# A change to a kernel

A Trainium2 kernel in raw Bass. Each change is traced through the code before it is run; then its result is given, and at the end why.

## The inputs

From the reference program:

~~~python
D_MODEL = 1024
BATCH = 1
SEQ = 512
DEPTH = 1
MEM_LEN = 256
ATTN_HEADS = 16
ATTN_KV_HEADS = 4
HEAD_DIM = 64
WINDOW = 128
BLOCK = 128
SSD_EXPAND = 2
D_INNER = SSD_EXPAND * D_MODEL
SSD_HEAD_DIM = 64
SSD_HEADS = D_INNER // SSD_HEAD_DIM
SSD_GROUPS = 8
D_STATE = 128
CONV_K = 5
CHUNK = 128
X_HEADS = 4
X_HEAD_DIM = 128
D_FF = 4 * D_MODEL
EPS = 1e-6
Q_W = ATTN_HEADS * HEAD_DIM
KV_W = ATTN_KV_HEADS * HEAD_DIM
BC_W = SSD_GROUPS * D_STATE
XBC_W = D_INNER + 2 * BC_W
DT_W = 2 * SSD_HEADS
GATE_W = 2 * D_MODEL
OFF_K = Q_W
OFF_V = OFF_K + KV_W
OFF_Z = OFF_V + KV_W
OFF_XBC = OFF_Z + D_INNER
OFF_DT = OFF_XBC + XBC_W
OFF_GATE = OFF_DT + DT_W
D_IN_PROJ = OFF_GATE + GATE_W
CHUNK_2 = 64
ROPE_THETA = 10000.0
A_HEADS = 8
A_DK = 64
A_DV = 64
CONV_K_2 = 4
B_HEADS = 8
B_KV_HEADS = 2
B_HD = 64
IDX_HEADS = 8
IDX_HD = 64
TOPK_MAX = 256
N_GROUPS = 4
EXPERTS_PER_GROUP = 4
N_EXPERTS = N_GROUPS * EXPERTS_PER_GROUP
TOPK_IN_GROUP = 2
D_EXPERT = 256
A_QK_W = A_HEADS * A_DK
def setup_inputs(seed=0):
    out = dict(first_inputs(seed))
    for name, value in second_inputs(seed + 1).items():
        if name != "x":
            out[name + "_2"] = value
    return out
def setup_inputs(seed=0):
    import zlib
    import numpy as np
    out = dict(_drawn_inputs(seed))
    spreads = {}
    factors = {'attn_sink': 7.432,
     'conv_b': 2.708,
     'd_skip': 3.666,
     'norm_cross': 5.583,
     'norm_mem': 5.48,
     'b_gate_2': 5.098,
     'a_norm_g_2': 3.445,
     'b_router_group_2': 27.217,
     'b_router_expert_2': 12.046,
     'final_norm_g_2': 8.0,
     'norm_ffn': 3.907,
     'norm2_g_2': 3.138}
    for name, (base, spread) in spreads.items():
        noise = np.random.default_rng([zlib.crc32(name.encode()), seed]).standard_normal(out[name].shape)
        drawn = base * np.exp(spread * noise) if base else spread * noise
        out[name] = jnp.asarray(drawn.astype(out[name].dtype))
    for name, factor in factors.items():
        out[name] = (out[name] * factor).astype(out[name].dtype)
    return out
~~~

## The kernel

This version passes the check below. Parts that the changes do not touch are left out, as marked.

~~~python
from contextlib import ExitStack
import numpy as np
import concourse.bass as bass
from concourse import mybir
ALU = mybir.AluOpType
ACT = mybir.ActivationFunctionType
F32 = mybir.dt.float32
I32 = mybir.dt.int32
F32R = mybir.dt.float32r
AX = mybir.AxisListType
P = 128
T = 512
NT = T // P
D = 1024
DC = D // P
BANK = 512
EPS = 1e-6
# ... lines 18 to 35 left out
BH, BKV = 8, 2
# ... lines 37 to 39 left out
EXPERTS, EG, DE = 16, 4, 256
# ... lines 41 to 56 left out
class Core:
    def __init__(self, nc, ctx):
        self.nc, self.ctx = nc, ctx
        self.ps = ctx.enter_context(nc.psum_tensor("ps", [P, 8, BANK], F32))
        self.ring = ctx.enter_context(nc.sbuf_tensor("ring", [P, 2, 4096], F32))
# ... lines 62 to 101 left out
        for at in (hi_at, lo_at):
# ... lines 103 to 114 left out
    def take(self, *shape):
        n = int(np.prod(shape))
        assert self.top + n <= self.arena_size, (self.top, n)
        v = self.arena[:, self.top:self.top + n]
        self.top += n
        if len(shape) == 2:
            v = v.rearrange("p (a b) -> p a b", a=shape[0])
        elif len(shape) == 3:
            v = v.rearrange("p (a b c) -> p a b c", a=shape[0], b=shape[1])
        elif len(shape) == 4:
            v = v.rearrange("p (a b c d) -> p a b c d", a=shape[0], b=shape[1], c=shape[2])
        return v
# ... lines 127 to 150 left out
class Signal:
    def __init__(self, sem, base):
        self.sem, self.base = sem, base
    def at(self, n):
        return self.sem, self.base + n
class Beside:
    def __init__(self, steps, costs=None, at=None, **engines):
        self.steps, self.engines, self.at = steps, engines, at
# ... lines 159 to 171 left out
class Project:
    SLOT = 2048
    RAW = 4
    def __init__(self, core, jobs, repeat=1, start=None, params=None, lead=None, beside=None, between_loads=None,
                 banks=4, rests="dve"):
        self.BANKS, self.rests = banks, rests
        self.core, self.repeat, self.pair, self.start = core, repeat, core.weights, start
# ... lines 179 to 183 left out
        count = {"act": 0, "dve": 0}
# ... lines 185 to 205 left out
        self.count, self.chunks, self.follows = count, chunks, follows
# ... lines 207 to 231 left out
    def raw(self, k):
        par = k % self.RAW
        half = self.core.ring[:, par // 2, :]
        return half[:, (par % 2) * self.SLOT:(par % 2 + 1) * self.SLOT]
    def sync(self, sp):
        core = self.core
# ... lines 238 to 270 left out
        core, n = self.core, self.width(k)
# ... lines 272 to 274 left out
    def split_lo(self, eng, k, r):
        core, n = self.core, self.width(k)
        eng.wait_ge(core.hi_made, self.slot0 + k + 1 + r * self.n)
        eng.tensor_tensor(self.pair.lo[:, self.home(k), 0:n], self.raw(k)[:, 0:n],
                          self.pair.hi[:, self.home(k), 0:n].bitcast(F32), ALU.subtract).then_inc(core.split, 1)
    def wait_needs(self, eng, step, r):
        if step["needs"]:
            for e, c in step["needs"].items():
                if c:
                    eng.wait_ge(self.core.unit_stored[e], self.stored0[e] + c + r * self.count[e])
# ... lines 285 to 314 left out
    def source_lo(self, dve, k, r):
        if k < self.n and self.plan[k]["source"]:
            step = self.plan[k]
            j = step["j"]
            for c in range(j.kc):
                dve.wait_ge(self.core.pair_hi, self.chunk0 + step["chunks"] + c + 1 + r * self.chunks)
                dve.tensor_tensor(j.act.lo[:, c, 0:j.nt], j.source[:, c, 0:j.nt],
                                  j.act.hi[:, c, 0:j.nt].bitcast(F32), ALU.subtract).then_inc(self.core.pair_made, 1)
    def multiply(self, pe, k, r):
        core, nc = self.core, self.core.nc
# ... lines 325 to 331 left out
        for u in range(j.per_slot):
            m = first + u
            bank = m % self.BANKS
            if m >= self.BANKS or self.repeat > 1:
                e, c, f, _ = self.units[m - self.BANKS]
# ... lines 337 to 339 left out
                pe.wait_ge(core.unit_stored[e], self.stored0[e] + c + r * self.count[e])
# ... lines 341 to 362 left out
    def put(self, eng, name, k, r):
        core, step = self.core, self.plan[k]
        j, i, first = step["j"], step["i"], step["first"]
        for u in range(j.per_slot):
            m = first + u
            self.aside(name, eng, self.pieces_before(k, u + 1))
            if j.on == name:
                eng.wait_ge(core.unit_ready, self.unit0 + m + 1 + r * len(self.units))
                if j.with_last:
                    e, c = self.units[m - j.per_slot][:2]
                    eng.wait_ge(core.unit_stored[e], self.stored0[e] + c + r * self.count[e])
# ... lines 374 to 444 left out
def columns_of(w, kc, width, base=0, row0=0):
    view = w.rearrange("(k p) n -> p k n", p=P)
    return lambda i, r: view[:, row0:row0 + kc, base + i * width:base + (i + 1) * width]
class NormedPair:
    def __init__(self, core, src, gain, root, whole, pair, may_write):
        self.core, self.src, self.gain, self.root, self.whole, self.pair = core, src, gain, root, whole, pair
# ... lines 451 to 462 left out
    def vector(self, dve, c):
# ... lines 464 to 466 left out
        if 1 <= c <= DC:
            dve.wait_ge(self.core.pair_hi, self.chunk0 + c)
            dve.tensor_tensor(self.pair.lo[:, c - 1, :], self.whole[:, c - 1, :], self.pair.hi[:, c - 1, :].bitcast(F32),
                              ALU.subtract).then_inc(self.core.pair_made, 1)
class TokenScale:
    def __init__(self, core, src, sq, scale, diag, small):
        self.core, self.src, self.sq, self.scale, self.diag, self.small = core, src, sq, scale, diag, small
        self.n_squares, self.n_summed, self.n_var, self.n_root = core.norm_counts(DC + 1, 2, 2, 1)
    def scalar(self, act):
        squares, summed, var_ready, root_ready = self.core.norm_sems
        v, r, a = self.small
        for c in range(DC):
            act.activation(self.sq[:, c, :], self.src[:, c, :], ACT.Square).then_inc(squares, 1)
        act.wait_ge(var_ready, self.n_var + 1)
        act.activation(r, v, ACT.Sqrt).then_inc(root_ready, 1)
    def tensor(self, pe, step):
        core = self.core
# ... lines 484 to 494 left out
    def vector(self, dve):
        core = self.core
# ... lines 497 to 507 left out
        dve.tensor_scalar(v, core.ps[:, 4, 0:NT], 1.0 / D, EPS, ALU.mult, ALU.add).then_inc(var_ready, 1)
# ... lines 509 to 515 left out
class TokenScaleOfTwo:
    def __init__(self, core, src, sq, moving, scale, diag, one, both, small):
        self.core, self.src, self.sq, self.moving, self.scale, self.diag = core, src, sq, moving, scale, diag
        self.one, self.both, self.small = one, both, small
        self.n_squares, self.n_summed, self.n_var, self.n_root = core.norm_counts(DC, 2, 3, 2)
    def scalar(self, act):
        squares, summed, var_ready, root_ready = self.core.norm_sems
        v, r, a = self.small
        for c in range(DC):
            act.activation(self.sq[:, c, :], self.src[:, c, :], ACT.Square).then_inc(squares, 1)
        for n, root in enumerate((self.one, r)):
            act.wait_ge(var_ready, self.n_var + n + 1)
            act.activation(root, v, ACT.Sqrt).then_inc(root_ready, 1)
    def tensor(self, pe, step):
        core = self.core
# ... lines 531 to 543 left out
    def vector(self, dve):
        core = self.core
# ... lines 546 to 549 left out
        dve.tensor_scalar(v, sums[:, :, 0], 1.0 / D, EPS, ALU.mult, ALU.add).then_inc(var_ready, 1)
# ... lines 551 to 556 left out
        dve.tensor_scalar(v, a, EPS, None, ALU.add).then_inc(var_ready, 1)
# ... lines 558 to 577 left out
def mixer_kernel(nc, IN, out, debug):
    with ExitStack() as ctx:
        core = Core(nc, ctx)
        ps = core.ps
        sem = core.semaphore
        core.norm_sems = [core.semaphore(n) for n in ("squares_ready", "squares_summed", "variance_ready", "root_ready")]
        core.scaled, core.scaled_count = core.semaphore("norm_scaled"), 0
# ... lines 585 to 588 left out
        core.ident = core.take(P)
        core.ones = core.take(P)
        LE, GT, LT, GE = (core.take(P) for _ in range(4))
# ... lines 592 to 595 left out
        pieces, at = [], 0
        for name, n in (("norm_mix", 8), ("norm_cross", 8), ("norm_mem", 8), ("norm_ffn", 8), ("norm_final", 8),
                        ("ssd_norm", 16), ("conv_b", 32), ("conv_w", 160), ("norm1_g_2", 8), ("norm2_g_2", 8),
                        ("b_gate_2", 16), ("conv_w_2", 48), ("final_norm_g_2", 8)):
            flat = IN[name]
            flat = {1: lambda a: a.rearrange("(r c) -> r c", c=P),
# ... lines 602 to 613 left out
        core.top = -(-core.top // 8) * 8
        x_at = core.top
        xT = core.take(DC, T)
# ... lines 617 to 624 left out
        def stage_load():
# ... lines 626 to 645 left out
            def vector(dve):
                dve.memset(rows, 0.0).then_inc(s_prow, 1)
                for c in range(DC // 2):
                    dve.wait_ge(s_turned, c + 1)
                    dve.tensor_copy(xT[:, c, :], ps[:, c, :]).then_inc(s_copied, 1)
# ... lines 651 to 672 left out
        def turn(src, dst, chunks, nt=T):
            base = turns[0]
# ... lines 675 to 680 left out
            def vector(dve):
                for c in range(chunks):
                    dve.wait_ge(s_turned_to, base + c + 1)
# ... lines 684 to 742 left out
        def softplus_vector(dve, part, x, scratch, ready, base):
# ... lines 744 to 748 left out
            elif part == 1:
                dve.wait_ge(ready[1], base + 1)
# ... lines 751 to 771 left out
        def stage_attention():
# ... lines 773 to 792 left out
            U = HEADS * NT
            top, shift, total, den = (core.take(U) for _ in range(4))
# ... lines 795 to 852 left out
            def park_x(sp):
                core.begin(sp, before)
                sp.dma_start(x_parked, xT).then_inc(s_x_parked, 16)
# ... lines 856 to 972 left out
            def scalar(act, u):
                if u == 31:
                    act.wait_ge(softplus_sems[0], 1)
                    act.activation(soft[0], soft[0], ACT.Exp).then_inc(softplus_sems[1], 1)
                if 4 <= u < U + 4:
# ... lines 978 to 983 left out
                    act.activation(pr[:, n % PR, 0:w + 1], s[:, n % S, 0:w + 1], ACT.Exp, bias=shift[:, n:n + 1],
                                   accum_out=total[:, n:n + 1]).then_inc(probs_ready, 1)
# ... lines 986 to 1040 left out
        def softplus(x, u, a, b, ready, base, act_too):
# ... lines 1042 to 1045 left out
            def scalar(act):
                act.wait_ge(r0, base + 1)
                act.activation(u, u, ACT.Exp).then_inc(r1, 1)
            return vector, scalar
        expert_signals, router_signals = [], []
        def stages_ssd(attnT, gate_a):
# ... lines 1052 to 1092 left out
            def decay_vector(dve, step):
# ... lines 1094 to 1107 left out
                if step == 4:
# ... lines 1109 to 1120 left out
                    dve.tensor_tensor(rounded[turn_lo][0:2 * H, :], rounded[turn_lo][0:2 * H, :].bitcast(F32),
                                      rounded[turn_hi][0:2 * H, :].bitcast(F32), ALU.subtract).then_inc(s_a_ready, 1)
            def decay_scalar(act, step):
                if step == 0:
                    act.wait_ge(s_par, 48)
                    act.activation(alog, alog, ACT.Exp).then_inc(s_a, 1)
# ... lines 1127 to 1132 left out
                if step == 2:
                    act.wait_ge(s_sums, 1)
                    flat = lambda t: t.rearrange("p d c h -> p (d c h)")
                    act.activation(flat(into), ps[:, 4, 0:2 * NT * H], ACT.Exp)
                    act.activation(flat(whole), ps[:, 5, 0:2 * NT * H], ACT.Exp)
                    act.activation(flat(wst), ps[:, 6, 0:2 * NT * H], ACT.Exp).then_inc(s_exp, 1)
# ... lines 1139 to 1194 left out
            ss, vv, rr, aa = (core.take(NT) for _ in range(4))
# ... lines 1196 to 1198 left out
            later = dict(zip(
# ... lines 1200 to 1210 left out
            (w_landed0, w_landed1, u_ready, u_copied, z_ready, z_stored, conv_ready, feat_ready, turned,
             tok_ready, xw_ready, st_ready, prev_ready, cb_ready, cb_read, am_ready, diff_ready, ex_ready, m_ready,
             y_ready, y_read, y_done, ss_ready, v_ready, root_ready, y_final, y_turned, y_stored, diag_done, pads_zeroed) = (
                sem(f"ssd_{n}" + (f"_then_expert_{later[n]}" if n in later else "")) for n in (
# ... lines 1215 to 1222 left out
            w_hi, w_split = (sem(f"ssd_{n}_then_expert_{later[n]}") for n in ("weights_hi_made", "weights_split"))
# ... lines 1224 to 1312 left out
            def ssd_tensor(pe):
# ... lines 1314 to 1354 left out
                def front(g, turn_last):
                    for j in range(3):
# ... lines 1357 to 1362 left out
                        mm.then_inc(turned, 1)
# ... lines 1364 to 1415 left out
            def ssd_scalar(act):
                def weights_hi(g, n):
                    src, hi, _ = weights_of(n)
# ... lines 1419 to 1446 left out
                def to_tokens(g):
                    for j in range(3):
                        act.wait_ge(turned, g * 3 + (j + 1))
# ... lines 1450 to 1457 left out
                def decay(g, n):
# ... lines 1459 to 1461 left out
                    act.activation(ex[:, n // 2 % 2, n % 2, :], ps[:, SUMS[n % 2], :], ACT.Exp).then_inc(ex_ready, 1)
# ... lines 1463 to 1473 left out
                def square(g, c):
# ... lines 1475 to 1477 left out
                    act.activation(junk[:, c % 2, :], y[:, c, :], ACT.Square, accum_out=ss[:, c:c + 1]).then_inc(ss_ready, 1)
# ... lines 1479 to 1498 left out
                def root(g):
                    act.wait_ge(v_ready, g + 1)
                    act.activation(rr, vv, ACT.Sqrt).then_inc(root_ready, 1)
# ... lines 1502 to 1542 left out
            def ssd_vector(dve):
                def weights_lo(g, n):
                    src, hi, lo = weights_of(n)
                    dve.wait_ge(w_hi, g * 5 + (n + 1))
                    dve.tensor_tensor(lo, src, hi.bitcast(F32), ALU.subtract).then_inc(w_split, 1)
# ... lines 1548 to 1611 left out
                def norm(g):
                    dve.wait_ge(ss_ready, g * 4 + 4)
                    dve.tensor_scalar(vv, ss, 1.0 / GW, EPS, ALU.mult, ALU.add).then_inc(v_ready, 1)
# ... lines 1615 to 1663 left out
            def unpark(sp):
# ... lines 1665 to 1669 left out
                sp.dma_start(xT, x_parked).then_inc(s_unparked, 16)
# ... lines 1671 to 1693 left out
            flat = hT.rearrange("p c t -> p (c t)")
# ... lines 1695 to 1716 left out
            def mem_scalar(act, step):
                if step == 1:
                    act.wait_ge(s_turned_to, mem_turned + 4)
                    for b in range(4):
                        src = ps[:, 4 + b, :].rearrange("p (c t) -> p c t", c=2)
                        act.activation(memT[:, 2 * b:2 * b + 2, :], src, ACT.Copy)
                        act.activation(mem_sq[:, 2 * b:2 * b + 2, :], src, ACT.Square).then_inc(mem_squares, 1)
                if step == 3:
                    act.wait_ge(mem_var, n_var + 1)
                    act.activation(mem_r, mem_v, ACT.Sqrt).then_inc(mem_root, 1)
            def mem_vector(dve, step):
                if step == 3:
                    dve.wait_ge(mem_summed, n_summed + 1)
                    dve.tensor_scalar(mem_v, ps[:, 4, 0:MEM], 1.0 / D, EPS, ALU.mult, ALU.add).then_inc(mem_var, 1)
# ... lines 1731 to 1760 left out
        def stages_cross(memT):
# ... lines 1762 to 1768 left out
            U = X_HEADS * NT
            shift, total, den = (core.take(U) for _ in range(3))
# ... lines 1771 to 1841 left out
            def scalar(act):
                for u in range(U + 2):
                    if u < U:
# ... lines 1845 to 1847 left out
                        act.activation(pr[:, u % 3, :], ps[:, u % 3, 0:MEM], ACT.Exp, bias=shift[:, u:u + 1],
                                       accum_out=total[:, u:u + 1]).then_inc(probs_ready, 1)
# ... lines 1850 to 1901 left out
        def stages_second():
# ... lines 1903 to 1947 left out
            s_pos, s_inv, s_trig, s_fturned, s_copied2, s_padded = (
                sem(f"sparse_{n}") for n in ("positions_landed", "frequencies_made", "sines_ready", "turned", "copied",
# ... lines 1950 to 1957 left out
            def params(sp):
                core.begin(sp, before)
                sp.dma_start(x_parked, xT).then_inc(s_x_parked, 16)
# ... lines 1961 to 2036 left out
            def conv_vector(dve, n):
# ... lines 2038 to 2061 left out
                if n == 21:
                    dve.drain()
                    dve.tensor_scalar(v, v, EPS, None, ALU.add).then_inc(v_ready, 1)
# ... lines 2065 to 2074 left out
            def conv_scalar(act, n):
                if n == 0:
# ... lines 2077 to 2080 left out
                    act.activation(alog, alog, ACT.Exp).then_inc(s_a, 1)
# ... lines 2082 to 2100 left out
                if 17 <= n < 21:
# ... lines 2102 to 2104 left out
                    act.activation(squares[:, n - 17, :], tok[:, n - 17, 0:2 * AH * AD], ACT.Square).then_inc(sq_ready, 1)
                if n == 21:
                    act.wait_ge(v_ready, 1)
                    act.activation(norm_r[1], norm_r[0], ACT.Sqrt).then_inc(root_ready, 1)
# ... lines 2109 to 2164 left out
            tmp = core.take(2, 8 * 32)
# ... lines 2166 to 2184 left out
            shift, total, den = (core.take(NT, BH) for _ in range(3))
# ... lines 2186 to 2216 left out
            for place, t in enumerate(ORDER):
                table += [("score", t, h) for h in range(IH)]
                cost += [0.3] * IH
                waiting = [n for n, (of, _) in enumerate(batches) if of in ORDER[:place] and n >= probs]
# ... lines 2221 to 2480 left out
            base = r_at + 4 * T
# ... lines 2482 to 2484 left out
            U = core.take(2 * 4 * AD)
# ... lines 2486 to 2542 left out
            X, XT, NTr = ([[ring[:, 4 * i + 2 * par + h] for h in range(2)] for par in range(2)] for i in range(3))
# ... lines 2544 to 2556 left out
            (steps, sums, decays, prods, n_made, n_turned, nt_copied, lmasked, y_made, y_copied, z_made, x_up,
             uw_ready, uw_copied, ws_ready, v_made, out_made, state_up, qk_made, x_start, x_turned, xt_copied) = (
                sem(f"delta_{n}_") for n in names)
# ... lines 2560 to 2738 left out
            def delta_scalar(act):
                def decays_of(n):
# ... lines 2741 to 2743 left out
                    for d in range(2):
                        act.wait_ge(sums, 2 * n + d + 1)
                        act.activation(E[:, d, :], start_bank[d], ACT.Exp).then_inc(decays, 1)
# ... lines 2747 to 2791 left out
            def delta_vector(dve):
# ... lines 2793 to 2808 left out
                def start_x(c):
# ... lines 2810 to 2815 left out
                    for h in range(2):
                        dve.tensor_tensor(X[c % 2][h], over(core.ident), X[c % 2][h], ALU.subtract).then_inc(x_start, 1)
                def start_xt(c):
# ... lines 2819 to 2824 left out
                    for h in range(2):
                        dve.tensor_tensor(XT[c % 2][h], over(core.ident), XT[c % 2][h], ALU.subtract).then_inc(x_start, 1)
                def new_values(c):
                    dve.wait_ge(ws_ready, c + 1)
                    dve.tensor_tensor(V, U, scan_bank[0], ALU.subtract).then_inc(v_made, 1)
# ... lines 2830 to 2904 left out
            def out_scalar(act, step):
                if step == 0:
                    for t in range(NT):
                        act.activation(sqs[:, t, :], O[:, t, 0:512], ACT.Square).then_inc(osq, 1)
                if step == 1:
                    act.wait_ge(ov, 1)
                    act.activation(r, v, ACT.Sqrt).then_inc(oroot, 1)
# ... lines 2912 to 2918 left out
            def out_vector(dve, step):
                if step == 0:
# ... lines 2921 to 2926 left out
                    dve.tensor_scalar(v, v, 1.0 / AD, EPS, ALU.mult, ALU.add).then_inc(ov, 1)
# ... lines 2928 to 2961 left out
            def gates_and_stream(sp):
# ... lines 2963 to 2965 left out
                sp.dma_start(xT, x_parked).then_inc(s_unparked, 16)
# ... lines 2967 to 2997 left out
        def stages_moe():
            LG = EG + EXPERTS
            SPARE = TILES - EXPERTS
            x_tok = core.take(NT, D)
            up_raw = [core.ring[:, i // 2, i % 2 * 2048:(i % 2 + 1) * 2048] for i in range(4)] + \
                [core.take(2048) for _ in range(2)]
            down_raw = [core.take(2048) for _ in range(2)]
            share = core.take(2, NT)
            var_in, root_in, newton_in = (core.take(NT) for _ in range(3))
            slot_i, expert_i = core.take(2, NT).bitcast(I32), core.take(8).bitcast(I32)
            rows_i = core.take(TILES + 1).bitcast(I32)
            mark = core.top
            wP = [core.take_pair(DC, 2 * DE) for _ in range(2)]
# ... lines 3011 to 3017 stand in the diff
            lane = core.take(P)
            core.top = core.weights_at - 192
# ... lines 3020 to 3024 left out
            tile_of, place_in = core.take(2 * NT), core.take(2 * NT)
            ss = core.take(NT, 2)
# ... lines 3027 to 3033 stand in the diff
            spare_f, slot_f = core.take(SPARE), core.take(2, NT)
            assert core.top <= core.weights_at - 192
# ... lines 3036 to 3038 left out
            small = xT.rearrange("p c t -> p (c t)")
# ... lines 3040 to 3051 left out
            squares = core.take(NT, D)
            var, root, newton = (core.take(NT) for _ in range(3))
            core.top = mark
            (in_squares, in_var, in_root, in_scale, gained, gained_turned, weights_scaled, in_scaled) = router_signals
            s_up, s_down, s_router, s_h, s_y, s_back = (
                [sem(f"expert_{n}_{i}") for i in range(k)] for n, k in (
# ... lines 3058 to 3060 left out
            (logits_made, turned, places_made, x_copied, consts, arg_ready, exps, sel_made, sums_made, slots_made, spares_made, w_hi, w_split, rows_turned, rows_hi, rows_split, up_made, silu_made, act_made, act_turned, act_copied, down_made, y_act, y_dve, joined, sq_made, var_made, root_made, normed) = expert_signals
            w1v = IN["w_exp_gate_2"][0].rearrange("e (p k) n -> e p k n", p=P)
            w3v = IN["w_exp_up_2"][0].rearrange("e (p k) n -> e p k n", p=P)
# ... lines 3064 to 3069 stand in the diff
                return view[e] if isinstance(e, int) else view[bass.ds(e, 1)].rearrange("a p k n -> (a p) k n")
            def prefetch(sp):
# ... lines 3072 to 3077 left out
                sp.dma_start(rb[:, EG:LG], broadcast(IN["b_router_expert_2"], EXPERTS)).then_inc(s_router[0], 16)
# ... lines 3079 to 3089 left out
            def sync(sp):
                for t in range(NT):
                    sp.wait_ge(*in_scaled.at(NT + t + 1))
# ... lines 3093 to 3111 left out
                sp.dma_start(gain, broadcast(IN["final_norm_g_2"], D)).then_inc(s_router[0], 16)
                for t in range(NT):
                    sp.wait_ge(*normed.at(t + 1))
# ... lines 3115 to 3130 stand in the diff
                mm.then_inc(logits_made.sem, 1)
                for n in range(2 * NT):
# ... lines 3133 to 3141 stand in the diff
                                                 gained_x[:, 4 * half + c, t * P:(t + 1) * P], core.ident)
# ... lines 3143 to 3150 stand in the diff
                                          stop=n == 2 * NT - 1)
                mm.then_inc(rows_listed, 1)
                def turn_rows(i):
# ... lines 3154 to 3158 left out
                    for k in range(DC):
                        mm = nc.tensor.transpose(ps[:, k // 4, k % 4 * P:(k % 4 + 1) * P],
                                                 row_raw[i % 2].rearrange("p (m k) -> p k m", k=DC)[:, k, :], core.ident)
# ... lines 3162 to 3195 left out
                def turn_last_parts():
# ... lines 3197 to 3199 left out
                    mm.then_inc(sums_made.sem, 1)
                def join_rows():
                    pe.wait_ge(*exps.at(2))
# ... lines 3203 to 3231 left out
            def scalar(a):
# ... lines 3233 to 3242 left out
                def rows_hi_(i):
                    for half in range(2):
                        a.wait_ge(*rows_turned.at(2 * i + half + 1))
                        if i >= 2:
# ... lines 3247 to 3275 stand in the diff
                    if t:
                        a.wait_ge(*act_turned.at(t))
                        a.activation(actT[(t - 1) % 2], ps[:, 4, 0:DE].rearrange("p (k n) -> p k n", k=2), ACT.Copy)\
# ... lines 3279 to 3284 left out
                        if t >= 3:
                            a.wait_ge(s_y[(t - 1) % 2], 16 * ((t - 1) // 2))
                        a.activation(y[(t - 1) % 2][:, 0:512], ps[:, 5, :], ACT.Copy).then_inc(y_act.sem, 1)
# ... lines 3288 to 3294 stand in the diff
                for t in range(NT):
                    a.wait_ge(*joined.at(t + 1))
                    a.activation(squares[:, t, :], x_tok[:, t, :], ACT.Square, accum_out=var[:, t:t + 1])\
                        .then_inc(sq_made.sem, 1)
                    if t % 2:
                        a.wait_ge(*var_made.at(t // 2 + 1))
                        a.activation(root[:, t - 1:t + 1], var[:, t - 1:t + 1], ACT.Sqrt).then_inc(root_made.sem, 1)
            def row_max(dve, dst, src):
                dve.tensor_reduce(dst, src, AX.X, ALU.max)
                dve.drain()
            def along(t):
                return t.unsqueeze(2).to_broadcast([P, NT, EG])
            def first_of(dve, one, src, top):
                ranks = rank.unsqueeze(1).to_broadcast([P, NT, EG])
                dve.tensor_tensor(one, src, along(top), ALU.is_equal)
                dve.drain()
                dve.tensor_tensor(one, one, ranks, ALU.mult)
                dve.drain()
                row_max(dve, best, one)
                dve.tensor_tensor(one, ranks, along(best), ALU.is_equal)
                dve.drain()
            def in_norm(dve):
# ... lines 3317 to 3336 stand in the diff
                dve.tensor_tensor(logit, logit, rb.unsqueeze(1).to_broadcast([P, NT, LG]), ALU.add)
                dve.drain()
                dve.tensor_copy(g4, logit[:, :, 0:EG])
# ... lines 3340 to 3346 stand in the diff
                dve.drain()
# ... lines 3348 to 3367 stand in the diff
                for one, chosen in ((top1, first16), (one2, second16)):
                    dve.tensor_tensor(chosen.rearrange("p t (g k) -> p t g k", g=EG),
                                      one1.unsqueeze(3).to_broadcast([P, NT, EG, EG]),
# ... lines 3371 to 3376 stand in the diff
                    dve.tensor_reduce(share[:, n, :], tmp, AX.X, ALU.add)
                    dve.drain()
                dve.tensor_tensor(sm, share[:, 0, :], share[:, 1, :], ALU.add)
                dve.drain()
                dve.reciprocal(sm, sm)
                dve.drain()
                dve.tensor_tensor(sm, sm, mm1, ALU.mult)
                dve.drain()
                for n in range(2):
# ... lines 3386 to 3400 stand in the diff
                    dve.drain()
                    dve.scalar_tensor_tensor(out=extra, in0=count, scalar=k * P + 0.5, in1=extra, op0=ALU.is_gt, op1=ALU.add)
                dve.drain()
# ... lines 3404 to 3406 left out
                for n in (1, 2, 4, 8):
                    dve.tensor_copy(b[:, 0:n], a[:, 0:n])
                    dve.tensor_tensor(b[:, n:EXPERTS], a[:, n:EXPERTS], a[:, 0:EXPERTS - n], ALU.add)
                    dve.drain()
                    a, b = b, a
                dve.tensor_tensor(b, a, extra, ALU.subtract)
                dve.tensor_tensor(ends, a.unsqueeze(1).to_broadcast([P, SPARE, EXPERTS]), order, ALU.is_le)
                dve.drain()
                dve.tensor_scalar(b, b, float(EXPERTS - 1), float(P), ALU.add, ALU.mult)
                dve.tensor_reduce(spare_f, ends, AX.X, ALU.add)
                dve.drain()
# ... lines 3418 to 3423 stand in the diff
                dve.tensor_tensor(el16, el16, slots16.unsqueeze(1).to_broadcast([P, NT, EXPERTS]), ALU.mult)
                dve.tensor_tensor(place, place, base16.unsqueeze(1).to_broadcast([P, NT, EXPERTS]), ALU.add)
                dve.drain()
                dve.tensor_tensor(place, place, el16, ALU.add)
                dve.drain()
                for chosen in (first16, second16):
                    dve.tensor_tensor(chosen, chosen, place, ALU.mult)
                dve.drain()
                for n, chosen in enumerate((first16, second16)):
                    dve.tensor_reduce(slot_f[:, n, :], chosen, AX.X, ALU.add)
# ... lines 3434 to 3438 left out
                dve.tensor_reduce(tile_of, over_edge, AX.X, ALU.add)
                dve.tensor_tensor(in_tile, over_edge[:, :, 0:TILES], over_edge[:, :, 1:TILES + 1], ALU.subtract)
                dve.drain()
                dve.scalar_tensor_tensor(out=place_in, in0=tile_of, scalar=-float(P), in1=slots, op0=ALU.mult, op1=ALU.add)
                dve.tensor_tensor(row_in_tile, in_tile, token.unsqueeze(2).to_broadcast([P, 2 * NT, TILES]), ALU.mult)
                dve.drain()
# ... lines 3445 to 3450 stand in the diff
                dve.wait_ge(rows_listed, 1)
                dve.tensor_copy(rows_i[:, 0:TILES], ps[:, 1, 0:TILES])
                dve.drain().then_inc(slots_made.sem, 1)
            def vector(dve):
                def weights_lo(i):
                    for j in range(2):
                        n = 2 * (i % 3) + j
                        dve.wait_ge(*w_hi.at(2 * i + j + 1))
                        dve.tensor_tensor(wP[i % 2].lo[:, :, j * DE:(j + 1) * DE],
                                          up_raw[n].rearrange("p (k n) -> p k n", k=DC),
                                          wP[i % 2].hi[:, :, j * DE:(j + 1) * DE].bitcast(F32), ALU.subtract)\
                            .then_inc(w_split.sem, 1)
                def rows_lo(i):
                    for half in range(2):
                        dve.wait_ge(*rows_hi.at(2 * i + half + 1))
# ... lines 3466 to 3492 left out
                def join(t):
# ... lines 3494 to 3498 left out
                    for half in range(2):
                        part = x_tok[:, t, half * 512:(half + 1) * 512]
                        ins = dve.tensor_tensor(part, ps[:, JOIN_BANKS[t][half], :], part, ALU.add)
                    ins.then_inc(joined.sem, 1)
                def variance(t):
                    dve.wait_ge(*sq_made.at(t + 2))
                    dve.tensor_scalar(var[:, t:t + 2], var[:, t:t + 2], 1.0 / D, EPS, ALU.mult, ALU.add)\
                        .then_inc(var_made.sem, 1)
                def roots(t):
                    dve.wait_ge(*root_made.at(t // 2 + 1))
                    newton_rsqrt(core, dve, *(z[:, t:t + 2] for z in (var, root, newton)))
                def scaled(t):
# ... lines 3511 to 3516 stand in the diff
                variance(0)
                roots(0)
# ... lines 3519 to 3526 left out
            def pool(gp):
                gp.iota(base16, pattern=[[P, EXPERTS]], base=0, channel_multiplier=0, allow_small_or_imprecise_dtypes=True)
# ... lines 3529 to 3582 left out
        core.top = mark2
# ... lines 3584 to 3586 left out
        core.top = mark2 = core.top - DC * T
# ... lines 3588 to 3593 left out
        core.top = mark2
# ... lines 3595 to 3616 left out
        with nc.Block() as block:
            @block.sync
            def _(sp):
# ... lines 3620 to 3624 left out
            def _(pe):
                program(pe, "pe")
            @block.vector
            def _(dve):
                program(dve, "dve")
            @block.scalar
            def _(act):
                program(act, "act")
            @block.gpsimd
            def _(gp):
                program(gp, "pool")
_DEBUG = {}
def kernel(**inputs):
# ... lines 3638 to 3641 left out
    for name, value in inputs.items():
        a = np.ascontiguousarray(value)
        arrays[f"in_{name}"] = a
        IN[name] = nc.dram_tensor(f"in_{name}", a.shape, mybir.dt.from_np(a.dtype), kind="ExternalInput").ap()
# ... lines 3646 to 3653 left out
~~~

## The check

Each version is built for the chip and then run in the instruction-level simulator with its race detector on. The run must end, and the outputs must be finite and agree with the reference within bounds. A version can fail by a data race, a semaphore race, a deadlock, NaN or inf, wrong values, a read of memory that it has not written, or a refusal by the build. The simulator fills memory that was never written with NaN and refuses most reads of bytes that still belong to an earlier tile.

## Change 1, to the kernel above

~~~diff
--- before.py
+++ after.py
@@ -3011,7 +3011,7 @@
             after = core.top
             rowsP = [core.take_pair(DC, P) for _ in range(2)]
             core.top = after
-            squares_in = core.take(2 * NT, 512)
+            squares_in = core.take(DC, T)
             of_slot = core.take(2 * NT, P)
             over_edge = core.take(2 * NT, TILES + 1)
             in_tile, row_in_tile = core.take(2 * NT, TILES), core.take(2 * NT, TILES)
@@ -3027,7 +3027,7 @@
             rank, best = core.take(EG), core.take(NT)
             g4, e4, one1, one2, top1, tmp = (core.take(NT, EG) for _ in range(6))
             el16, mm1, mm2, sm = core.take(NT, EXPERTS), core.take(NT), core.take(NT), core.take(NT)
-            first16, second16, sel, place, total = (core.take(NT, EXPERTS) for _ in range(5))
+            first16, second16, sel, place = (core.take(NT, EXPERTS) for _ in range(4))
             base16, slots16 = core.take(EXPERTS), core.take(EXPERTS)
             count, extra, scan_a, scan_b = (core.take(EXPERTS) for _ in range(4))
             ends, order = core.take(SPARE, EXPERTS), core.take(SPARE, EXPERTS)
@@ -3064,6 +3064,7 @@
             w2v = IN["w_exp_down_2"][0].rearrange("e (p k) n -> e p k n", p=P)
             wg = IN["w_router_group_2"][0].rearrange("(k p) n -> p k n", p=P)
             we = IN["w_router_expert_2"][0].rearrange("(k p) n -> p k n", p=P)
+            squares_summed = Signal(weights_scaled.sem, weights_scaled.base)
             before = len(stages)
             split_before = core.slots
             def of_expert(view, e):
@@ -3115,16 +3116,14 @@
                     sp.dma_start(out[0, t * P:(t + 1) * P, :], x_tok[:, t, :]).then_inc(s_out, 16)
                 sp.wait_ge(s_out, 16 * NT)
             def tensor(pe):
-                for n in range(2 * NT):
-                    t, half = n // 2, n % 2
-                    if n >= 6:
-                        pe.wait_ge(*x_copied.at(n - 5))
-                    for c in range(4):
-                        mm = nc.tensor.transpose(ps[:, 2 + n % 6, c * P:(c + 1) * P],
-                                                 xT[:, 4 * half + c, t * P:(t + 1) * P], core.ident)
-                    mm.then_inc(turned.sem, 1)
                 pe.wait_ge(*weights_scaled.at(1))
                 for t in range(NT):
+                    if t == NT - 1:
+                        pe.wait_ge(*squares_summed.at(2))
+                        for s in range(NT):
+                            mm = nc.tensor.matmul(ps[:, 1, s:s + 1], squares_in[:, 0, s * P:(s + 1) * P], core.ones[:, 0:1],
+                                                  start=True, stop=True)
+                        mm.then_inc(logits_made.sem, 1)
                     for c in range(DC):
                         mm = nc.tensor.matmul(ps[:, 0, t * 32:t * 32 + LG], xT[:, c, t * P:(t + 1) * P], wr[:, c, :],
                                               start=c == 0, stop=c == DC - 1)
@@ -3133,9 +3132,7 @@
                     half, t = n // NT, n % NT
                     if t == 0:
                         pe.wait_ge(*gained.at(4 * (half + 1)))
-                    if n < 6:
-                        pe.wait_ge(*x_copied.at(n + 7 if n < 2 else n + 1))
-                    else:
+                    if n >= 6:
                         pe.wait_ge(*in_scaled.at(n - 5))
                     for c in range(4):
                         mm = nc.tensor.transpose(ps[:, 2 + n % 6, c * P:(c + 1) * P],
@@ -3143,8 +3140,24 @@
                     mm.then_inc(gained_turned.sem, 1)
                 pe.wait_ge(*sel_made.at(1))
                 flat = sel.rearrange("p t e -> p (t e)")
-                nc.tensor.matmul(ps[:, 0, 0:64], LT, flat, start=True, stop=True)
                 nc.tensor.matmul(ps[:, 0, 64:128], core.ones, flat, start=True, stop=True).then_inc(sums_made.sem, 1)
+                nc.tensor.matmul(ps[:, 0, 0:64], LT, flat, start=True, stop=False)
+                for t in range(NT - 1):
+                    later = NT - 1 - t
+                    mm = nc.tensor.matmul(ps[:, 0, (t + 1) * EXPERTS:NT * EXPERTS].rearrange("p (t e) -> p t e", t=later),
+                                          core.ones, sel[:, t:t + 1, :].to_broadcast([P, later, EXPERTS]),
+                                          start=False, stop=t == NT - 2)
+                mm.then_inc(sums_made.sem, 1)
+                for n in range(2 * NT):
+                    t, half = n // 2, n % 2
+                    if n < 2:
+                        pe.wait_ge(*in_scaled.at(n + 7))
+                    if n >= 6:
+                        pe.wait_ge(*x_copied.at(n - 5))
+                    for c in range(4):
+                        mm = nc.tensor.transpose(ps[:, 2 + n % 6, c * P:(c + 1) * P],
+                                                 xT[:, 4 * half + c, t * P:(t + 1) * P], core.ident)
+                    mm.then_inc(turned.sem, 1)
                 pe.wait_ge(*places_made.at(1))
                 for n in range(2 * NT):
                     mm = nc.tensor.matmul(ps[:, 1, 0:TILES], of_slot[:, n, :], row_in_tile[:, n, :], start=n == 0,
@@ -3247,29 +3260,32 @@
                             a.wait_ge(*up_made.at(i - 1))
                         a.activation(rowsP[i % 2].hi[:, 4 * half:4 * half + 4, :],
                                      ps[:, half, :].rearrange("p (k n) -> p k n", k=4), ACT.Copy).then_inc(rows_hi.sem, 1)
-                for n in range(2 * NT):
-                    a.wait_ge(*x_copied.at(n + 1))
-                    a.activation(squares_in[:, n, :], x_tok[:, n // 2, n % 2 * 512:(n % 2 + 1) * 512], ACT.Square,
-                                 accum_out=ss[:, n // 2, n % 2:n % 2 + 1]).then_inc(in_squares.sem, 1)
-                a.wait_ge(*in_var.at(1))
-                a.activation(root_in, var_in, ACT.Sqrt).then_inc(in_root.sem, 1)
                 for c in range(DC):
+                    a.activation(squares_in[:, c, :], xT[:, c, :], ACT.Square).then_inc(in_squares.sem, 1)
+                for c in range(DC):
+                    if c == 4:
+                        a.wait_ge(*in_var.at(1))
+                        a.activation(root_in, var_in, ACT.Sqrt).then_inc(in_root.sem, 1)
                     a.activation(gained_x[:, c, :], xT[:, c, :], ACT.Copy, scale=col["norm2_g_2"][:, c:c + 1])\
                         .then_inc(gained.sem, 1)
-                a.wait_ge(*arg_ready.at(1))
-                a.activation(g4, g4, ACT.Exp)
-                a.activation(e4, e4, ACT.Exp)
-                a.drain().then_inc(exps.sem, 1)
                 a.wait_ge(*in_scale.at(1))
                 for n in range(2 * NT):
                     half, t = n // NT, n % NT
                     a.wait_ge(*gained_turned.at(n + 1))
                     a.activation(h_tok[:, t, half * 512:(half + 1) * 512], ps[:, 2 + n % 6, :], ACT.Copy,
                                  scale=root_in[:, t:t + 1]).then_inc(in_scaled.sem, 1)
+                a.wait_ge(*arg_ready.at(1))
+                a.activation(g4, g4, ACT.Exp)
+                a.activation(e4, e4, ACT.Exp)
+                a.drain().then_inc(exps.sem, 1)
                 def gate_hidden(t):
                     a.wait_ge(*up_made.at(t + 1))
                     a.activation(silu[t % 2], ps[:, 2 + t % 2, 0:DE], ACT.Silu).then_inc(silu_made.sem, 1)
                 weights_hi(0)
+                for n in range(2 * NT):
+                    a.wait_ge(*turned.at(n + 1))
+                    a.activation(x_tok[:, n // 2, n % 2 * 512:(n % 2 + 1) * 512], ps[:, 2 + n % 6, :], ACT.Copy)\
+                        .then_inc(x_copied.sem, 1)
                 rows_hi_(0)
                 weights_hi(1)
                 for t in range(TILES + 1):
@@ -3288,7 +3304,7 @@
                     if t == LAST:
                         gate_hidden(t)
                     if t == LAST - 7:
-                        a.wait_ge(*sums_made.at(2))
+                        a.wait_ge(*sums_made.at(3))
                         a.activation(last_turned.rearrange("p t n -> p (t n)"), ps[:, 7, :], ACT.Copy).then_inc(exps.sem, 1)
                     if t + 2 < TILES:
                         weights_hi(t + 2)
@@ -3317,20 +3333,21 @@
                 dve.wait_ge(s_router[0], 64)
                 dve.tensor_tensor(wr, wr, col["norm2_g_2"].unsqueeze(2).to_broadcast([P, DC, LG]), ALU.mult)\
                     .then_inc(weights_scaled.sem, 1)
-                for n in range(2 * NT):
-                    dve.wait_ge(*turned.at(n + 1))
-                    dve.tensor_copy(x_tok[:, n // 2, n % 2 * 512:(n % 2 + 1) * 512], ps[:, 2 + n % 6, :])\
-                        .then_inc(x_copied.sem, 1)
-                dve.wait_ge(*in_squares.at(2 * NT))
-                dve.tensor_tensor(var_in, ss[:, :, 0], ss[:, :, 1], ALU.add)
-                dve.drain()
-                dve.tensor_scalar(var_in, var_in, 1.0 / D, EPS, ALU.mult, ALU.add).then_inc(in_var.sem, 1)
+                for c in range(1, DC):
+                    if c == 1:
+                        dve.wait_ge(*in_squares.at(1))
+                    dve.wait_ge(*in_squares.at(c + 1))
+                    dve.tensor_tensor(squares_in[:, 0, :], squares_in[:, 0, :], squares_in[:, c, :], ALU.add)
+                    dve.drain()
+                dve.drain().then_inc(squares_summed.sem, 1)
+                dve.wait_ge(*logits_made.at(1))
+                dve.tensor_scalar(var_in, ps[:, 1, 0:NT], 1.0 / D, EPS, ALU.mult, ALU.add).then_inc(in_var.sem, 1)
                 dve.wait_ge(*in_root.at(1))
                 newton_rsqrt(core, dve, var_in, root_in, newton_in)
                 dve.drain().then_inc(in_scale.sem, 1)
             def router(dve):
                 dve.wait_ge(*consts.at(1))
-                dve.wait_ge(*logits_made.at(1))
+                dve.wait_ge(*logits_made.at(2))
                 dve.tensor_tensor(logit, ps[:, 0, 0:NT * 32].rearrange("p (t n) -> p t n", t=NT)[:, :, 0:LG],
                                   root_in.unsqueeze(2).to_broadcast([P, NT, LG]), ALU.mult)
                 dve.drain()
@@ -3340,7 +3357,6 @@
                 dve.drain()
                 row_max(dve, mm1, g4)
                 first_of(dve, one1, g4, mm1)
-                dve.tensor_tensor(g4, g4, along(mm1), ALU.subtract)
                 dve.tensor_tensor(el16.rearrange("p t (g k) -> p t g k", g=EG),
                                   logit[:, :, EG:LG].rearrange("p t (g k) -> p t g k", g=EG),
                                   one1.unsqueeze(3).to_broadcast([P, NT, EG, EG]), ALU.mult)
@@ -3348,20 +3364,12 @@
                 dve.tensor_reduce(e4, el16.rearrange("p t (g k) -> p t k g", g=EG), AX.X, ALU.add)
                 dve.drain()
                 row_max(dve, mm2, e4)
+                first_of(dve, top1, e4, mm2)
+                dve.tensor_tensor(g4, g4, along(mm1), ALU.subtract)
                 dve.tensor_tensor(e4, e4, along(mm2), ALU.subtract)
-                dve.drain().then_inc(arg_ready.sem, 1)
-                dve.wait_ge(*exps.at(1))
-                dve.tensor_reduce(mm1, g4, AX.X, ALU.add)
-                dve.tensor_reduce(mm2, e4, AX.X, ALU.add)
-                dve.drain()
-                dve.reciprocal(mm1, mm1)
-                dve.reciprocal(mm2, mm2)
-                dve.drain()
-                dve.tensor_tensor(e4, e4, along(mm2), ALU.mult)
-                dve.drain()
-                row_max(dve, sm, e4)
-                first_of(dve, top1, e4, sm)
-                dve.scalar_tensor_tensor(out=tmp, in0=top1, scalar=-2.0, in1=e4, op0=ALU.mult, op1=ALU.add)
+                dve.drain()
+                dve.scalar_tensor_tensor(out=tmp, in0=top1, scalar=-3.0e38, in1=e4, op0=ALU.mult, op1=ALU.add)\
+                    .then_inc(arg_ready.sem, 1)
                 dve.drain()
                 row_max(dve, sm, tmp)
                 first_of(dve, one2, tmp, sm)
@@ -3371,6 +3379,16 @@
                                       one.unsqueeze(2).to_broadcast([P, NT, EG, EG]), ALU.mult)
                 dve.drain()
                 dve.tensor_tensor(sel, first16, second16, ALU.add).then_inc(sel_made.sem, 1)
+            def shares(dve):
+                dve.wait_ge(*exps.at(1))
+                dve.tensor_reduce(mm1, g4, AX.X, ALU.add)
+                dve.tensor_reduce(mm2, e4, AX.X, ALU.add)
+                dve.drain()
+                dve.reciprocal(mm1, mm1)
+                dve.reciprocal(mm2, mm2)
+                dve.drain()
+                dve.tensor_tensor(e4, e4, along(mm2), ALU.mult)
+                dve.drain()
                 for n, one in enumerate((top1, one2)):
                     dve.tensor_tensor(tmp, e4, one, ALU.mult)
                     dve.drain()
@@ -3386,15 +3404,7 @@
                     dve.tensor_tensor(share[:, n, :], share[:, n, :], sm, ALU.mult)
             def places(dve):
                 dve.wait_ge(*sums_made.at(1))
-                dve.tensor_copy(total, ps[:, 0, 64:128].rearrange("p (t e) -> p t e", t=NT))
-                dve.tensor_copy(place[:, 0, :], ps[:, 0, 0:EXPERTS])
-                dve.drain()
-                for t in range(1, NT):
-                    if t > 1:
-                        dve.tensor_tensor(total[:, t - 1, :], total[:, t - 2, :], total[:, t - 1, :], ALU.add)
-                        dve.drain()
-                    dve.tensor_tensor(place[:, t, :], ps[:, 0, t * EXPERTS:(t + 1) * EXPERTS], total[:, t - 1, :], ALU.add)
-                dve.tensor_tensor(count, total[:, NT - 2, :], total[:, NT - 1, :], ALU.add)
+                dve.tensor_reduce(count, ps[:, 0, 64:128].rearrange("p (t e) -> p e t", t=NT), AX.X, ALU.add)
                 dve.drain()
                 dve.tensor_scalar(extra, count, P + 0.5, None, ALU.is_gt)
                 for k in (2, 3):
@@ -3418,6 +3428,9 @@
                 dve.tensor_tensor(slots16, b, base16, ALU.subtract)
                 dve.tensor_scalar(spare_f, spare_f, float(EXPERTS - 1), None, ALU.min)
                 dve.drain()
+                dve.wait_ge(*sums_made.at(2))
+                dve.tensor_copy(place.rearrange("p t e -> p (t e)"), ps[:, 0, 0:NT * EXPERTS])
+                dve.drain()
                 dve.tensor_scalar(el16, place, P - 0.5, None, ALU.is_gt)
                 dve.tensor_copy(expert_i[:, 0:SPARE], spare_f)
                 dve.drain().then_inc(spares_made.sem, 1)
@@ -3445,6 +3458,7 @@
                 dve.tensor_tensor(of_slot, place_in.unsqueeze(2).to_broadcast([P, 2 * NT, P]),
                                   lane.unsqueeze(1).to_broadcast([P, 2 * NT, P]), ALU.is_equal)
                 dve.drain().then_inc(places_made.sem, 1)
+                shares(dve)
                 dve.tensor_scalar(slot_f, slot_f, LAST * P - 1.0, None, ALU.min)
                 dve.drain()
                 dve.tensor_copy(slot_i, slot_f)
@@ -3511,6 +3525,7 @@
                     dve.scalar_tensor_tensor(out=x_tok[:, t, :], in0=x_tok[:, t, :], scalar=root[:, t:t + 1], in1=gain,
                                              op0=ALU.mult, op1=ALU.mult).then_inc(normed.sem, 1)
                 dve.wait_ge(*consts.at(2))
+                dve.wait_ge(*x_copied.at(2 * NT))
                 join(0)
                 join(1)
                 join(2)
~~~

### Trace

1. Hunks in order.
- `squares_in` becomes `take(DC, T)`. `total` is dropped.
- `squares_summed` is made as a second name for the semaphore of `weights_scaled`.
- PE: the x transposes move from the front to after the sums. Four matmuls put sums of squares in bank 1. The first six gained transposes lose their `x_copied` waits. The bank 0 sums are reordered, with prefix accumulation and a second increment.
- ACT: squares come from `xT`, the exps move later, and ACT now makes `x_tok` through `x_copied`. The last wait becomes `sums_made.at(3)`.
- DVE: chunk squares are added and variance is read from bank 1. Expert choice uses logits. `shares` is split off, `places` shortened, and the join gains an `x_copied` wait.

2. Space. `2 * NT * 512` and `DC * T` are both 4096 words, and `total` gives back 64 words. No growth.

3. Can `squares_summed` meet the wrong increment? `weights_scaled.at(1)` is met by the `wr` multiply. `at(2)` needs the later `dve.drain().then_inc(squares_summed.sem, 1)`. Both come from DVE, a strict FIFO queue by the Trainium skill's VectorE and PSUM pages, and seven additions with drains lie between. PE waits 1, then 2. Closed for the printed waits.

4. Squares. ACT increments `in_squares` once per chunk, eight in all. DVE waits 1, then 2 for c=1, 5 for c=4 and 8 for c=7. Each addition into `squares_in[:, 0, :]` is followed by a drain. PE waits `squares_summed.at(2)` and multiplies `squares_in[:, 0, s*128:(s+1)*128]` by `core.ones[:, 0:1]`, giving [128 tokens, 1] in `ps[:, 1, s]`. That is the sum over 1024 features for tile s, so `1.0 / D` still fits. The four outputs are single-matmul groups, so bits cleared by each start lose no partial sum.

5. Does the front of the stage deadlock? PE runs logits for t=0..2, waits for the DVE sums, writes bank 1, increments `logits_made` to 1, then does t=3 and increments to 2. DVE waits 1 for the variance and 2 in `router`. ACT issues gained 0..3 and then waits `in_var`, which needs only the first increment. All advance. DVE reads bank 1 while PE writes bank 0 for t=3 or banks 2 to 7 for the transposes: different banks.

6. Gained transposes. For n=0..5 the banks are 2..7, with no earlier writer now in this printed stage. At n=6 the wait is `in_scaled.at(1)`, which frees bank 2; at n=7 it is `at(2)`, freeing bank 3. ACT evacuates n after `gained_turned.at(n+1)`. Closed, with the crossing from the previous stage resting on left-out lines.

7. Expert choice. `first_of(dve, top1, e4, mm2)` uses the unshifted logits. Then `e4` loses its maximum, making the top exactly 0, and `tmp` there is -3.0e38, finite in fp32. Other entries keep their values, so the next maximum is the second expert. `arg_ready` is attached to the last DVE read of `e4` before the exps; the `g4` and `e4` subtractions were drained before it. After it, the printed router lines use `tmp`, `top1`, `one1`, `one2`, `sm` and the chosen masks, not `g4` or `e4`. `shares` waits `exps.at(1)` before reading the exponentials. Softmax preserves order, and a tie through underflow carries weight 0. Closed.

8. Sums on PE, first trip of the new order:
`nc.tensor.matmul(ps[:, 0, 64:128], core.ones, flat, start=True, stop=True).then_inc(sums_made.sem, 1)`
`nc.tensor.matmul(ps[:, 0, 0:64], LT, flat, start=True, stop=False)`
Three accumulating matmuls follow, to columns 16:64, 32:64 and 48:64, and the last increments again. With NT=4 and EXPERTS=16, tile t collects all of tiles 0..t-1, which is the intended prefix. The second start clears the bits of bank 0 but not the data in 64:128, and that group is finished. The arithmetic is right.

9. What does DVE do on the first increment? `places` holds `dve.wait_ge(*sums_made.at(1))` and then `dve.tensor_reduce(count, ps[:, 0, 64:128]...)`. `sums_made.at(2)` is awaited only later, before `tensor_copy(place..., ps[:, 0, 0:NT * EXPERTS])`. So from value 1 to value 2 DVE may read bank 0, all 128 partitions, while PE writes bank 0, columns 0:64, all 128 partitions. Does anything hold PE? Between the two matmuls no wait is printed, nor before the three accumulations; the first later wait is `in_scaled.at(7)`, after the writes. Nothing holds DVE either.

10. Do disjoint columns save it? The Trainium skill's PSUM page says two engines on one bank and 32-partition quadrant collide whether or not they touch the same bytes, that the hardware does not arbitrate, and that the read can return wrong data. It asks for semaphores by bank, not address. The removed code incremented only after both matmuls, so DVE then read an idle bank. The new early increment opens the conflict. In contrast, step 5 used bank 1 and had none. This suspicion stands.

11. x transposes. At n=0 and 1 PE waits `in_scaled.at(7)` and `at(8)`, freeing banks 2 and 3 and, with 8, all the rest. At n=6 `x_copied.at(1)` frees bank 2. ACT reaches that loop after `arg_ready`, the exps and `weights_hi(0)`; none of these printed waits needs `places_made`. PE then waits `places_made`, which DVE gives before `shares`. No cycle is printed.

12. `x_tok` is read by `join` after `x_copied.at(8)`. `rows_hi_(0)` follows the copies on ACT. `sums_made.at(3)` counts the two sum increments plus the one in `turn_last_parts`. `small` overlays `xT`, now read later; who writes it early, and who reads `share`, is left out.

13. Weighing: the values and waits traced otherwise agree. The fault met first is the unordered DVE read of bank 0 against PE's writes to the same bank and quadrants. It is open on every run by ordering, though the actual overlap depends on how soon DVE wakes and on whether the checker judges by bank rather than bytes. The forecast is a PSUM bank conflict reported as a data race.

Verdict before the run: it fails with a data race (chance of passing: 32 in 100).

### Result

The version failed with a data race.

~~~text
PsumBankConflict: PSUM bank conflict (core 0): DVE READ(ps) and the earlier PE WRITE(ps) both use PSUM bank 0, partitions 0-31, and nothing orders them: the earlier instruction is PE instruction #9510 and engine DVE is only synchronized with PE instructions through #9506.
Prior Instruction I-10656 :  PE Matmult out=[dt.float32@ps_set+48:[[4096, 128], [1, 16]]] in=[dt.float32@arena_set+35132:[[44800, 128], [1, 16]], dt.float32@arena_set+128:[[44800, 128], [1, 128]]] start_tensor_calc=False stop_tensor_calc=True tile_size=(128, 128) tile_position=(0, 0)  update:S[ssd_weighted_ready_then_expert_choice_sums_made]++1
Current Instruction I-15365 : DVE TensorReduce wait:S[ssd_weighted_ready_then_expert_choice_sums_made]>=17 out=[dt.float32@arena_set+35260:[[44800, 128], [1, 16]]] in=[dt.float32@ps_set+64:[[4096, 128], [1, 16], [16, 4]]] op=AluOpType.add axis=AxisListType.X 
~~~

## Trying a fix

Steps 9 and 10 found it: the DVE TensorReduce at `ps+64`, released at 17, meets PE #9510, the last prefix matmul at `ps+48`; DVE knows PE only through #9506. The totals need their own bank; bank 1 is idle there and keeps the early start.

~~~diff
--- before.py
+++ after.py
@@ -3141,5 +3141,5 @@
                 pe.wait_ge(*sel_made.at(1))
                 flat = sel.rearrange("p t e -> p (t e)")
-                nc.tensor.matmul(ps[:, 0, 64:128], core.ones, flat, start=True, stop=True).then_inc(sums_made.sem, 1)
+                nc.tensor.matmul(ps[:, 1, 64:128], core.ones, flat, start=True, stop=True).then_inc(sums_made.sem, 1)
                 nc.tensor.matmul(ps[:, 0, 0:64], LT, flat, start=True, stop=False)
                 for t in range(NT - 1):
@@ -3405,5 +3405,5 @@
             def places(dve):
                 dve.wait_ge(*sums_made.at(1))
-                dve.tensor_reduce(count, ps[:, 0, 64:128].rearrange("p (t e) -> p e t", t=NT), AX.X, ALU.add)
+                dve.tensor_reduce(count, ps[:, 1, 64:128].rearrange("p (t e) -> p e t", t=NT), AX.X, ALU.add)
                 dve.drain()
                 dve.tensor_scalar(extra, count, P + 0.5, None, ALU.is_gt)
~~~

DVE reads bank 1 while PE writes bank 0. The variance read of bank 1 precedes `sel_made`, and the row list enters bank 1 only after `places_made`, which follows the reduction, so both edges of the new use are ordered. No count or space changes. The remaining risk is a later fault that the stop hid, such as the late reads of `xT`, which `small` overlays, or the late `share`; both rest on left-out lines. A pass is more likely than not. Chance of passing: 82 in 100.

The patched version passed the check.

The run confirms that the count bank was the fault and that the early release, the prefix sums and the late x transposes hold in the simulator; the patched version was not run on a chip. The patch cures the fault: the counts go to bank 1, and in the printed lines nothing else uses that bank between `sel_made` and `places_made`. It gives up no overlap and no part of the change, and the printed lines show no second place to mend.

## Why change 1 failed

The deciding rule is in the Trainium skill's PSUM page: two engines in one bank and quadrant conflict even at disjoint columns, so an order by bytes is not enough. Before the change one increment stood after both matmuls, so a single wait covered bank 0.

A chip could be harmed too (not run): if the accesses overlap, the page gives `PSUM_COLLISION` and mostly wrong read data, without arbitration. Nothing prevents the overlap.

The trace in hindsight. The forecast was right, and steps 8 to 10 decided it. Step 3 credits the strict FIFO queue to the VectorE page as well; the PSUM page is the one to cite for it. Recounts agree: 16:64, 32:64 and 48:64 for the accumulations, `in_scaled.at(7)` as the next PE wait, and three increments for `sums_made.at(3)`. Step 13's doubt, "whether the checker judges by bank rather than bytes", is settled: by bank. The patched version, which alters only the bank of the counts, passed, so the simulator accepts the prefix sums and the late x transposes. Step 6 rested on left-out lines for the crossing from the previous stage, step 11 on the body of `weights_hi`, and step 12 on the early writer of `small` and the reader of `share`; the pass showed no fault at any of them. The trace named no second fault, and none appeared.

To carry over. When one completion increment over several matmuls is split so that a reader can start early, check whether the later matmuls write the same PSUM bank and quadrants as that read, even in other columns.
